# A change to a kernel

A Trainium2 kernel in raw Bass. Each change is traced through the code before it is run; then its result is given, and at the end why.

## The inputs

From the reference program:

~~~python
D_MODEL = 1024
BATCH = 1
SEQ = 256
DEPTH = 2
DEC_BATCH = 1
DEC_SEQ = 64
PAST_LEN = 256
CHUNK = 64
MLA_HEADS = 8
Q_RANK = 256
KV_RANK = 256
NOPE_DIM = 64
ROPE_DIM = 32
V_DIM = 64
ROPE_THETA = 10000.0
Q_BLOCK = 128
ATTN_SCALE = (NOPE_DIM + ROPE_DIM) ** -0.5
MLSTM_HEADS = 4
MLSTM_DH = 128
MLSTM_WIDTH = MLSTM_HEADS * MLSTM_DH
GMLP_GROUPS = 4
GMLP_DG = 128
GMLP_WIDTH = GMLP_GROUPS * GMLP_DG
GMLP_CHUNK = 128
BRANCH_WIDTH = 512
N_BRANCH = 3
N_EXPERTS = 16
N_GROUPS = 4
EXPERTS_PER_GROUP = N_EXPERTS // N_GROUPS
TOP_K = 2
D_EXPERT = 256
D_SHARED = 256
DN_ALPHA = (2 * DEPTH) ** 0.25
DN_BETA = (8 * DEPTH) ** -0.25
EPS = 1e-5
IN_SIZES = (Q_RANK, KV_RANK, ROPE_DIM, MLSTM_WIDTH, MLSTM_WIDTH, MLSTM_WIDTH,
            MLSTM_HEADS, MLSTM_HEADS, MLSTM_WIDTH, GMLP_WIDTH, GMLP_WIDTH, N_BRANCH * D_MODEL)
D_IN = sum(IN_SIZES)
FGATE_OFF = sum(IN_SIZES[:7])
kernel_name = 'streaming_hybrid_mla_mlstm_gmlp_moe'
~~~

The reference program's inputs, by name, type and shape:

~~~text
x_prompt: float32 [1, 256, 1024]
x_sample: float32 [1, 64, 1024]
cache_mla_ckv: float32 [2, 1, 256, 256]
cache_mla_krope: float32 [2, 1, 256, 32]
state_mlstm_c: float32 [2, 1, 4, 128, 128]
state_mlstm_n: float32 [2, 1, 4, 128]
state_mlstm_m: float32 [2, 1, 4]
w_in: float32 [2, 1024, 6696]
b_in: float32 [2, 6696]
q_norm_g: float32 [2, 256]
kv_norm_g: float32 [2, 256]
w_uq: float32 [2, 256, 768]
w_ukv: float32 [2, 256, 1024]
gmlp_ln_g: float32 [2, 512]
gmlp_ln_b: float32 [2, 512]
gmlp_ws: float32 [2, 4, 128, 128]
gmlp_bs: float32 [2, 4, 128]
w_branch: float32 [2, 3, 512, 1024]
w_out: float32 [2, 1024, 1024]
ln1_g: float32 [2, 1024]
ln1_b: float32 [2, 1024]
router_w: float32 [1024, 16]
router_b: float32 [16]
moe_w_gate: float32 [2, 16, 1024, 256]
moe_w_up: float32 [2, 16, 1024, 256]
moe_w_down: float32 [2, 16, 256, 1024]
shared_w_gate: float32 [2, 1024, 256]
shared_w_up: float32 [2, 1024, 256]
shared_w_down: float32 [2, 256, 1024]
ln2_g: float32 [2, 1024]
ln2_b: float32 [2, 1024]
~~~

## The kernel

This version passes the check below. Parts that the changes do not touch are left out, as marked.

~~~python
from contextlib import ExitStack
import concourse.bass as bass
import numpy as np
from concourse import mybir
F32, F16 = mybir.dt.float32, mybir.dt.float16
ALU = mybir.AluOpType
ACT = mybir.ActivationFunctionType
AXX = mybir.AxisListType.X
P = 128
DM, L = 1024, 2
TP, TS, PAST = 256, 64, 256
T = TP + TS
KD = DM // P
HEADS, NOPE, ROPE, VD, RANK = 8, 64, 32, 64, 256
MH, DH, CH = 4, 128, 64
NCH = T // CH
GW = 512
EXPERTS, GROUPS, PER_GROUP, DE = 16, 4, 4, 256
ALPHA = (2 * L) ** 0.25
# ... lines 20 to 28 left out
XS = 4.0
# ... lines 30 to 33 left out
SLOTS = 4
LEAD = 3
RAW = 8
BLK = 8 * P
# ... lines 38 to 42 left out
U0 = O0 + KD
D0 = U0 + 4 * (EXPERTS + 1)
D1 = D0 + EXPERTS + 1
NB = D1 + EXPERTS + 1
assert NB % SLOTS == 0 and MPER % SLOTS == 0 and APER % SLOTS == 0
C_FRONT, C_MLSTM, C_GATE = 0, 6, 22
C_QG, C_KVG, C_L1G, C_L1B, C_L2G, C_L2B, NPAR = 46, 48, 50, 58, 66, 74, 82
TILES = [(0, P), (P, P), (2 * P, TS)]
class Signal:
    def __init__(self, ctx, nc, name, per, before=0):
        self.sem, self.per, self.before = ctx.enter_context(nc.semaphore(name)), per, before
    def value(self, layer, n):
        return layer * self.per + (n + self.before)
def build_trunk(nc, d):
    with ExitStack() as ctx:
        def sb(name, shape, dt=F32):
            return ctx.enter_context(nc.sbuf_tensor(name, shape, dt))
        def sig(name, per, before=0):
            return Signal(ctx, nc, name, per, before)
        w32 = sb("w32", [P, RAW, BLK])
        whi = sb("whi", [P, SLOTS, BLK], F16)
        wlo = sb("wlo", [P, SLOTS, BLK], F16)
        xT = sb("xT", [P, KD * T])
        xhi = sb("xhi", [P, KD, T], F16)
        xlo = sb("xlo", [P, KD, T], F16)
        acc = sb("acc", [P, KD * T])
        ysq = sb("ysq", [P, 4, T])
# ... lines 70 to 93 left out
        mlo = arena_b[:, 4 * T:8 * T].bitcast(F16).rearrange("p (n t) -> p n t", t=T)
        par = sb("par", [P, L * NPAR])
# ... lines 96 to 101 stand in the diff
        m_init = sb("m_init", [MH, L])
        rw = sb("rw", [P, KD, EXPERTS])
# ... lines 104 to 110 left out
        ones_dm = sb("ones_dm", [P, P])
# ... lines 112 to 146 left out
        gu = sb("gu", [P, T])
# ... lines 148 to 155 left out
        hden = sb("hden", [P, T])
# ... lines 157 to 166 left out
        prob_t = ysq[:, :, :].rearrange("p a t -> p (a t)")[:, 0:6 * P].rearrange(
            "p (b i n) -> p b i n", b=2, i=3)
        mtmp = (gu, mo)
# ... lines 170 to 175 stand in the diff
        gate_hi, gate_lo = (f16_a[:, OT0 + GROUPS * (T + n * CAP):][:, 0:GROUPS * CAP] for n in range(2))
        gate32 = hout[0:EXPERTS, :]
        gt_hi = sb("gt_hi", [P, 3, EXPERTS], F16)
        gt_lo = sb("gt_lo", [P, 3, EXPERTS], F16)
        gm16 = sb("gm16", [P, 3, GROUPS], F16)
        place = sb("place", [P, 3, GROUPS])
        most = sb("most", [P, 1])
# ... lines 183 to 188 stand in the diff
        x_in2 = sig("x_in2", 0)
        par_in = sig("par_in", 0)
# ... lines 191 to 196 left out
        blk_done = sig("blk_done", NB)
        x_hi = sig("x_hi", 2 * KD, KD)
        x_split = sig("x_split", 2 * KD, KD)
# ... lines 200 to 251 left out
        m_hi = sig("m_hi", KD)
        m_lo = sig("m_lo", KD)
# ... lines 254 to 266 stand in the diff
        r_ps = sig("r_ps", 1)
        r_e = sig("r_e", 1)
# ... lines 269 to 284 left out
        yg_hi = sig("yg_hi", 2 * GROUPS)
        yg_lo = sig("yg_lo", 2 * GROUPS, 2)
        e_tanh = sig("e_tanh", EXPERTS)
        e_free = sig("e_free", EXPERTS, 2)
# ... lines 289 to 295 stand in the diff
        u_prod = sig("u_prod", 2 * (EXPERTS + 1))
        u_hi = sig("u_hi", 2 * (EXPERTS + 1))
# ... lines 298 to 301 left out
        def _(sp):
            H = KD // 2 * T
            sp.dma_start(xT[:, 0:H], d["x"][:, 0:H]).then_inc(x_in.sem, 16)
            sp.dma_start(xT[:, H:KD * T], d["x"][:, H:KD * T]).then_inc(x_in2.sem, 16)
# ... lines 306 to 308 left out
            for n in range(SLOTS):
                load(n)
                if n == 0:
                    sp.dma_start(par[:, :], d["par"]).then_inc(par_in.sem, 16)
            for dst, name in ((ident[:, :], "ident"), (mmask[:, :], "mmask"),
# ... lines 314 to 320 left out
                sp.dma_start(dst, d[name]).then_inc(consts_in.sem, 16)
            sp.dma_start(rb[:, :, :].rearrange("p a e -> p (a e)"),
                         d["rb"].partition_broadcast(P)).then_inc(consts_in.sem, 16)
            for n in range(SLOTS, L * NB):
                if n >= RAW:
# ... lines 326 to 332 stand in the diff
        @block.gpsimd
        def _(pool):
            nc.gpsimd.memset(ones[:, :], 1.0).then_inc(consts_set.sem, 1)
            nc.gpsimd.memset(ones_dm[:, :], 1.0 / DM).then_inc(consts_set.sem, 1)
# ... lines 337 to 340 left out
            for first in (num_ps, att_done, dc_ps, h_done, g_done, s_ps, sp_ps, o_lo, t_sb, stored,
                          m_used, yg_lo, e_free, e_prod, ot_ev):
                pool.sem_inc(first.sem, first.before)
            pool.wait_ge(consts_in.sem, 16 * N_CONST)
            G = nc.gpsimd
            for l in range(0, L):
# ... lines 347 to 359 left out
                pool.wait_ge(p_exp.sem, p_exp.value(l, 11))
# ... lines 361 to 374 stand in the diff
        @block.scalar
        def _(act):
            A = nc.scalar.activation
            def hi_at(l, n):
                n += l * NB
                if n < L * NB:
                    act.wait_ge(loaded[n % RAW].sem, 16 * (n // RAW + 1))
                    if n >= SLOTS:
# ... lines 383 to 415 stand in the diff
            for l in range(0, L):
                def hi_lead(g):
                    hi_at(l, g + LEAD)
                act.wait_ge(x_split.sem, x_split.value(l, 0))
# ... lines 420 to 426 left out
                    act.dma_start(dst, src).then_inc(layer_in.sem, 16)
# ... lines 428 to 437 stand in the diff
                    if g == 1:
# ... lines 439 to 441 left out
                        A(r_f[:, 3, :], r_f[:, 2, :], ACT.Ln, bias=1.0).then_inc(f_ln.sem, 1)
                    if g == 2:
                        act.wait_ge(layer_in.sem, layer_in.value(l, 96))
                        A(kv_hi[:, :, 0:PAST], cache.rearrange("p (k t) -> p k t", k=2), ACT.Copy,
                          scale=XS).then_inc(c_hi.sem, 1)
                    if g == 3:
                        act.wait_ge(z_ev.sem, z_ev.value(l, 3))
                        A(ysq[:, 0:2, :], zf[:, 1:3, :], ACT.Square).then_inc(sq_c.sem, 1)
                    if g == 5:
# ... lines 451 to 457 stand in the diff
                            A(rstd[:, k, :], bank[4 + k][:, 0:T], ACT.Ln, scale=DM / RANK,
                              bias=eps_col[:, 0:1])
# ... lines 460 to 499 left out
                for h in range(0, MH):
                    g0 = h * MPER + M0
                    def evac(step, dst, func, par_t, col, scale=UN):
                        act.wait_ge(blk_done.sem, blk_done.value(l, g0 + (step + 1)))
                        A(dst, bank[(M0 + step) % 4][:, 0:T], func, scale=scale,
                          bias=par_t[:, bass.ds(col, 1)]).then_inc(z_ev.sem, 1)
# ... lines 506 to 516 left out
                    for i, (t0, n) in enumerate(TILES):
                        a = A(dec_w[0:n, i, 0:n], mrow_m[0:n, bass.ds(h * T + t0, n)], ACT.Exp,
                              bias=cols[0:n, bass.ds(h + i * MH, 1)])
# ... lines 520 to 547 left out
                for hf in range(0, 2):
# ... lines 549 to 566 left out
                    def gate_tanh(j):
                        act.wait_ge(blk_done.sem, blk_done.value(l, g0 + (3 + j)))
                        A(gates[:, bass.ds((hf * 6 + (12 + j)) * T, T)],
                          bank[(A0 + 2 + j) % 4][:, 0:T], ACT.Tanh, scale=UN / 2,
                          bias=par_h[:, bass.ds(hf * 6 + (C_GATE + 12 + j), 1)]).then_inc(z_ev.sem, 1)
                    def exps(j):
# ... lines 573 to 577 left out
                        if j % 3 < 2:
                            A(prob[:, j % 2, 0:P], b[:, 0:P], ACT.Exp, scale=ATT_SCALE,
                              bias=sm[:, 2:3], accum_out=sm[:, 4:5])
                            A(prob[:, j % 2, P:3 * P], b[:, P:3 * P], ACT.Exp, scale=ATT_SCALE,
                              bias=sm[:, 3:4], accum_out=sm[:, 5:6]).then_inc(p_exp.sem, 1)
                        else:
                            A(prob[:, j % 2, 0:T], b[:, 0:T], ACT.Exp, scale=ATT_SCALE,
                              bias=sm[:, 2:3], accum_out=sm[:, 4:5]).then_inc(p_exp.sem, 1)
# ... lines 586 to 598 left out
                    def out_hi(p):
                        act.wait_ge(o_ps.sem, o_ps.value(l, hf * 6 + (3 * p + 3)))
                        A(br_hi[:, bass.ds((hf * 2 + p) * T, T)], bank[7][:, 0:T], ACT.Copy,
                          scale=XS).then_inc(o_hi.sem, 1)
# ... lines 603 to 614 left out
                for k in range(0, 3):
                    for j in range(4):
                        hi_at(l, k * 4 + (B0 + j + LEAD))
                for c in range(KD):
                    act.wait_ge(m_used.sem, m_used.value(l, 17 + c))
# ... lines 620 to 634 stand in the diff
                    for n in range(3 * j, 3 * j + 3):
                        act.wait_ge(xt_ps.sem, xt_ps.value(l, n + 1))
                        A(x_tok[:, n * 512:(n + 1) * 512], bank[4 + n % 3][:, :], ACT.Copy
                          ).then_inc(xt_ev.sem, 1)
                act.wait_ge(r_ps.sem, r_ps.value(l, 1))
# ... lines 640 to 646 stand in the diff
                    act.wait_ge(blk_done.sem, blk_done.value(l, U0 + 2 * f + 1))
                    A(ht[:, :], bank[UPB[2 * f]][:, 0:T], ACT.Tanh, scale=UN / 2).then_inc(u_tanh.sem, 1)
                def shared_hi(f):
                    act.wait_ge(u_prod.sem, u_prod.value(l, f + 1))
                    A(hhi[:, f * T:(f + 1) * T], h2[:, :], ACT.Copy, scale=UN * UN * XS / 2
                      ).then_inc(u_hi.sem, 1)
                shared_tanh(0)
                for j in range(1, 4):
# ... lines 655 to 660 stand in the diff
                def expert_hi(e, W, h0):
                    g0 = e * 4 + (U0 + 4)
                    for f in range(2):
# ... lines 664 to 666 left out
                        act.wait_ge(blk_done.sem, blk_done.value(l, g0 + (2 * f + 1)))
# ... lines 668 to 671 left out
                        A(hhi[:, bass.ds((e * 2 + f) * W + h0, W)], h2[:, 0:W], ACT.Copy,
                          scale=UN * UN * XS / (2 * GS)).then_inc(u_hi.sem, 1)
# ... lines 674 to 732 left out
                with act.Else():
# ... lines 734 to 755 left out
                    for i in range(0, 3):
                        for j in range(4):
# ... lines 758 to 766 stand in the diff
            def lo_at(l, n):
                n += l * NB
                if n < L * NB:
                    dve.wait_ge(hi_done.sem, n + 1)
                    V.scalar_tensor_tensor(wlo[:, n % SLOTS, :], w32[:, n % RAW, :], WS,
# ... lines 772 to 831 stand in the diff
                V.tensor_copy(m_at[:, 5:6], m_init[:, bass.ds(l, 1)])
# ... lines 833 to 836 left out
                V.tensor_tensor_scan(r_b, scan_keep[:, :], r_f[:, 0, :], 0.0, ALU.mult, ALU.add)
                dve.drain()
# ... lines 839 to 845 stand in the diff
                                       ).then_inc(c_lo.sem, 1)
# ... lines 847 to 865 left out
                V.tensor_tensor(chunks(r_x[:, 1, 0:TP]), chunks(r_x[:, 0, 0:TP]), m_p, ALU.add)
                V.tensor_scalar(r_x[:, 1, TP:T], r_x[:, 0, TP:T], m_at[:, 5:6], None, ALU.add)
                V.tensor_tensor(r_x[:, 2, :], r_x[:, 0, :], r_b, ALU.subtract)
# ... lines 869 to 876 stand in the diff
                dve.drain()
                V.tensor_tensor(kr[:, PAST:KEYS], kr_t[:, 0, :], kr_t[:, 1, :], ALU.add
                                ).then_inc(kr_done.sem, 1)
                def tok_out(b, dst2, dst1, row, last):
                    V.scalar_tensor_tensor(dst2, bank[b][:, 0:2 * P].rearrange("p (i n) -> p i n", i=2),
                                           UN, row.unsqueeze(1).broadcast_to([P, 2, P]), ALU.mult,
                                           ALU.add)
# ... lines 884 to 890 stand in the diff
                            V.tensor_tensor(znorm[:, 2 * k:2 * k + 2, :], zf[:, 1 + 2 * k:3 + 2 * k, :],
                                            rstd[:, k:k + 1, :].broadcast_to([P, 2, T]), ALU.mult
                                            ).then_inc(z_norm.sem, 1)
                    dve.wait_ge(blk_done.sem, blk_done.value(l, 7 + i))
# ... lines 895 to 900 left out
                V.scalar_tensor_tensor(cq_lo[:, 1, :], znorm[:, 1, :], par_x[:, C_QG + 1:C_QG + 2],
                                       cq_hi[:, 1, :], ALU.mult, ALU.subtract).then_inc(c_lo.sem, 1)
# ... lines 903 to 906 left out
                V.scalar_tensor_tensor(kv_lo[:, 1, PAST:KEYS], znorm[:, 3, :],
                                       par_x[:, C_KVG + 1:C_KVG + 2], kv_hi[:, 1, PAST:KEYS], ALU.mult,
                                       ALU.subtract).then_inc(c_lo.sem, 1)
# ... lines 910 to 1076 left out
                for k in range(0, 3):
                    for j in range(4):
                        lo_at(l, k * 4 + (B0 + j + LEAD))
                        dve.wait_ge(blk_done.sem, blk_done.value(l, k * 4 + (B0 + j + 1)))
                        dve.wait_ge(acc_zero.sem, acc_zero.value(l, 1))
                        dve.wait_ge(z_ev.sem, z_ev.value(l, 54))
                        for i in range(2):
# ... lines 1084 to 1088 left out
                            V.tensor_tensor(acc[:, c * T:(c + 1) * T], acc[:, c * T:(c + 1) * T],
                                            mtmp[c % 2][:, :], ALU.add).then_inc(m_used.sem, 1)
                for c in range(KD):
                    dve.wait_ge(m_hi.sem, m_hi.value(l, c + 1))
                    V.scalar_tensor_tensor(mlo[:, c, :], acc[:, c * T:(c + 1) * T], UN * XS / 2,
                                           mhi[:, c, :], ALU.mult, ALU.subtract).then_inc(m_lo.sem, 1)
                dve.wait_ge(rw_h.sem, rw_h.value(l, 1))
                V.scalar_tensor_tensor(rw_lo[:, :, :], rw[:, :, :], WS, rw_hi[:, :, :], ALU.mult,
                                       ALU.subtract).then_inc(rw_l.sem, 1)
                for c in range(KD):
                    lo_lead(O0 + c)
# ... lines 1100 to 1109 stand in the diff
                dve.wait_ge(r_e.sem, r_e.value(l, 1))
                S, SB, SM, EQ, KY, O1, O2 = range(1, 8)
                V.tensor_scalar(rt[:, S], rt[:, 0], 1.0, None, ALU.add)
# ... lines 1113 to 1206 left out
                V.scalar_tensor_tensor(gt_lo[:, :, :], rt[:, 7], GS, gt_hi[:, :, :], ALU.mult,
                                       ALU.subtract).then_inc(gt_l.sem, 1)
# ... lines 1209 to 1212 left out
                def expert_lo(e, W):
                    g0 = e * 4 + (U0 + 4)
                    for f in range(2):
                        lo_at(l, g0 + (2 * f + LEAD))
                        lo_at(l, g0 + (2 * f + 1 + LEAD))
# ... lines 1218 to 1225 stand in the diff
                    shared_lo()
                    dve.wait_ge(g_hi.sem, g_hi.value(l, 1))
                    V.tensor_tensor(gate_lo[0:EXPERTS, :], bank[4][0:EXPERTS, :], gate_hi[0:EXPERTS, :],
                                    ALU.subtract).then_inc(g_lo.sem, 1)
# ... lines 1230 to 1233 left out
                    for ee in range(0, EXPERTS // 2):
                        for e2 in range(2):
# ... lines 1236 to 1256 left out
                            V.scalar_tensor_tensor(hlo[:, bass.ds(e * W2 + H0, W2)], h2[:, 0:W2],
                                                   UN * UN * XS / (2 * GS),
                                                   hhi[:, bass.ds(e * W2 + H0, W2)], ALU.mult,
                                                   ALU.subtract).then_inc(e_lo.sem, 1)
# ... lines 1261 to 1273 left out
                    for g in range(GROUPS):
                        for j in range(4):
# ... lines 1276 to 1281 stand in the diff
                with dve.Else():
                    dve.sem_inc(yg_lo.sem, 2 * GROUPS)
                    for s_ in (e_free, e_prod, e_lo):
                        dve.sem_inc(s_.sem, EXPERTS)
                    shared_lo()
                    dve.wait_ge(g_hi.sem, g_hi.value(l, 1))
                    V.tensor_tensor(gate_lo[0:EXPERTS, 0:T], gate32[:, :], gate_hi[0:EXPERTS, 0:T],
                                    ALU.subtract).then_inc(g_lo.sem, 1)
# ... lines 1290 to 1296 left out
                    dve.wait_ge(blk_done.sem, blk_done.value(l, D1))
                    half_out(0)
                    for i in range(0, 3):
                        for j in range(4):
# ... lines 1301 to 1306 stand in the diff
        @block.tensor
        def _(pe):
            M = nc.tensor.matmul
# ... lines 1310 to 1318 left out
            def x_rhs(part, k):
                return (xlo if part else xhi)[:, k, :]
            def ready(l, n):
                pe.wait_ge(lo_done.sem, lo_done.value(l, n + 1))
            def z_block(l, n, s, b):
                ready(l, n)
                group(bank[b][:, 0:T], range(8), s, x_rhs).then_inc(blk_done.sem, 1)
            def tok_block(l, n, s, b):
                ready(l, n)
                for i, (t0, m) in enumerate(TILES):
                    j = 0
                    for k in range(KD):
                        for x, w in ((xhi, whi), (xhi, wlo), (xlo, whi)):
                            ins = M(bank[b][0:m, i * P:(i + 1) * P], x[:, k, t0:t0 + m],
                                    w[:, s, k * P:(k + 1) * P], start=(j == 0), stop=(j == 3 * KD - 1))
# ... lines 1334 to 1349 stand in the diff
                    pe.wait_ge(z_ev.sem, z_ev.value(l, n))
# ... lines 1351 to 1367 stand in the diff
                        pe.wait_ge(consts_in.sem, 16 * N_CONST)
                        pe.wait_ge(r_exp.sem, r_exp.value(l, 1))
# ... lines 1370 to 1384 left out
                for h in range(0, MH):
# ... lines 1386 to 1418 left out
                    for num, b in ((True, bank[4]), (False, bank[5])):
                        for i, (t0, n) in enumerate(TILES):
                            M(b[:, t0:t0 + n], v_tok[0:n, i, :] if num else ones[0:n, :],
                              att[0:n, i, 0:n], start=True, stop=False)
                            for j, (c, st) in enumerate(((1, 0), (2, 1), (3, 2), (4, 4))):
                                if t0 <= c * CH < t0 + n:
                                    last = (c + 1) * CH == t0 + n
# ... lines 1426 to 1536 left out
                for k in range(0, 3):
# ... lines 1538 to 1540 left out
                    for j in range(4):
# ... lines 1542 to 1548 left out
                        a.then_inc(blk_done.sem, 1)
                for c in range(KD):
                    ready(l, O0 + c)
                    if c >= 4:
                        pe.wait_ge(y_done.sem, y_done.value(l, c - 3))
                    for k in range(KD):
                        if c == 0:
                            pe.wait_ge(m_lo.sem, m_lo.value(l, k + 1))
                        for w, m in ((whi, mhi), (whi, mlo), (wlo, mhi)):
                            a = M(bank[(O0 + c) % 4][:, 0:T], w[:, (O0 + c) % SLOTS, k * P:(k + 1) * P],
                                  m[:, k, :], start=(k == 0 and w is whi and m is mhi),
# ... lines 1560 to 1565 stand in the diff
                ready(l, U0)
                for k in range(KD):
                    pe.wait_ge(x_split.sem, x_split.value(l, k + 1))
# ... lines 1569 to 1577 left out
                    if k == KD - 1:
                        u0.then_inc(blk_done.sem, 1)
                a.then_inc(r_ps.sem, 1)
                for j in range(4):
# ... lines 1582 to 1593 left out
                    for n in range(3 * j, 3 * j + 3):
                        part, half, t0 = n // 6, n // 3 % 2, min(n % 3 * P, T - P)
# ... lines 1596 to 1629 left out
                with pe.If(fits):
# ... lines 1631 to 1674 left out
                    def group_down(g, g2, hf):
# ... lines 1676 to 1678 left out
                        pe.wait_ge(ot_ev.sem, ot_ev.value(l, GROUPS))
                        if hf:
                            pe.wait_ge(y_done.sem, y_done.value(l, KD + 4))
                        pe.wait_ge(yg_lo.sem, yg_lo.value(l, g + (4 * hf - 1)))
                        for q in range(4):
                            n = (D0, D1)[hf] + 1 + q
                            ready(l, g * 4 + n)
                            for kt in range(2):
                                for w, h_ in ((whi, hhi), (wlo, hhi), (whi, hlo)):
                                    a = M(b[:, :], h_[:, bass.ds(g * (8 * CAP) + ((2 * q + kt) * CAP + H0),
                                                                 CAP)],
                                          w[:, n % SLOTS, kt * 512:(kt + 1) * 512],
                                          start=(q == 0 and kt == 0 and w is whi and h_ is hhi),
                                          stop=(q == 3 and kt == 1 and h_ is hlo))
# ... lines 1693 to 1705 stand in the diff
                    for gg in range(0, GROUPS // 2):
# ... lines 1707 to 1709 left out
                    pe.wait_ge(y_done.sem, y_done.value(l, KD + 2))
# ... lines 1711 to 1715 left out
                with pe.Else():
                    pe.sem_inc(xg_ps.sem, 20)
                    pe.sem_inc(ot_ps.sem, GROUPS)
# ... lines 1719 to 1735 left out
                    with pe.Fori(0, 3) as i:
                        for j in range(4):
                            down(l, i * 4 + (D0 + 1 + j), (D0 + 1 + j) % SLOTS, half0, i * 4 + (1 + j),
# ... lines 1739 to 1745 stand in the diff
                        for j in range(4):
                            down(l, i * 4 + (D1 + 1 + j), (D1 + 1 + j) % SLOTS, half1, i * 4 + (1 + j),
# ... lines 1748 to 1755 stand in the diff
    out = np.zeros((L, NB, P, BLK), np.float32)
# ... lines 1757 to 1759 left out
    cq, ckv, kr, q, k, v, gi, gf, go, gu, gv, gt = (int(n) for n in zin)
# ... lines 1761 to 1777 left out
    for hf in range(2):
        for n in range(6):
            z[A0 + APER * hf + 2 + n] = gts[12 + 6 * hf + n]
    par = np.zeros((P, L, NPAR), np.float32)
# ... lines 1782 to 1800 left out
        for hf in range(2):
# ... lines 1802 to 1857 left out
    w, par, rows = _blocks(inp)
# ... lines 1859 to 1888 left out
~~~

## The check

Each version is built for the chip and then run in the instruction-level simulator with its race detector on. The run must end, and the outputs must be finite and agree with the reference within bounds. A version can fail by a data race, a semaphore race, a deadlock, NaN or inf, wrong values, a read of memory that it has not written, or a refusal by the build. The simulator fills memory that was never written with NaN and refuses most reads of bytes that still belong to an earlier tile.

## Change 1, to the kernel above

~~~diff
--- before.py
+++ after.py
@@ -96,6 +96,7 @@
         par_c = sb("par_c", [P, NPAR])
         par_h = sb("par_h", [P, NPAR])
         par_x = sb("par_x", [P, NPAR])
+        par_a = sb("par_a", [P, NPAR])
         rows = sb("rows", [P, 4 * GW])
         ws_t = sb("ws_t", [P, 4 * P])
         c_init = sb("c_init", [P, MH * (DH + 1)])
@@ -170,6 +171,7 @@
         mu = mu_var[:, 0:2 * T].rearrange("p (n t) -> p n t", t=T)
         var = mu_var[:, 2 * T:4 * T].rearrange("p (n t) -> p n t", t=T)
         ln_r = q_in
+        y_pair = (gu[:, :], hden[:, :])
         rt = sb("rt", [P, 10, 3, EXPERTS])
         rp = sb("rp", [P, 3 * GROUPS, 6])
         rg = sb("rg", [P, 8, 3, GROUPS])
@@ -183,6 +185,7 @@
         most_i = sb("most_i", [P, 1], mybir.dt.int32)
         ht, h1, h2 = mq, mk, mo
         bank = [ctx.enter_context(nc.psum_tensor(f"bank{i}", [P, 512], F32)) for i in range(8)]
+        SQ1 = KD - 2
         loaded = [sig(f"loaded{s}", 0) for s in range(RAW)]
         consts_in = sig("consts_in", 0)
         x_in = sig("x_in", 0)
@@ -254,13 +257,15 @@
         acc_pre = sig("acc_pre", 2)
         y_done = sig("y_done", 2 * KD)
         y_sq = sig("y_sq", 2 * KD)
-        y_sum = sig("y_sum", 2)
-        sq_sum = sig("sq_sum", 2 * (KD - 2))
-        y_sub = sig("y_sub", 2 * (KD - 1))
+        y_sum = sig("y_sum", 4)
+        sq_sum = sig("sq_sum", SQ1 + 3)
+        y_sub = sig("y_sub", 2 * KD)
         ln_ps = sig("ln_ps", 2)
         ln_mu = sig("ln_mu", 2)
+        ln_musq = sig("ln_musq", 2)
         ln_var = sig("ln_var", 2)
         ln_std = sig("ln_std", 2)
+        x_res = sig("x_res", 1)
         ln_t = sig("ln_t", 2 * KD)
         rw_h = sig("rw_h", 1)
         rw_l = sig("rw_l", 1)
@@ -289,7 +294,7 @@
         e_prod = sig("e_prod", EXPERTS, 2)
         e_hi = sig("e_hi", EXPERTS)
         e_lo = sig("e_lo", EXPERTS)
-        sums = sig("sums", 2)
+        sums = sig("sums", 8)
         gb_ps = sig("gb_ps", EXPERTS)
         u_tanh = sig("u_tanh", 2 * (EXPERTS + 1))
         u_free = sig("u_free", 2 * (EXPERTS + 1))
@@ -326,7 +331,7 @@
                     sp.wait_ge(lo_done.sem, n - RAW + 1)
                 load(n)
             for c in range(2, KD + 1, 2):
-                sp.wait_ge(x_split.sem, x_split.value(L, c - KD))
+                sp.wait_ge(x_hi.sem, x_hi.value(L, c - KD))
                 sp.dma_start(d["y"][:, (c - 2) * T:c * T], xT[:, (c - 2) * T:c * T]
                              ).then_inc(stored.sem, 16)
             sp.wait_ge(stored.sem, stored.value(L, 16 * 4))
@@ -361,14 +366,14 @@
                 some = eps_col[:, 0:1].broadcast_to([P, KD * T])
                 G.tensor_tensor(acc[:, :], some, some, ALU.subtract).then_inc(acc_zero.sem, 1)
                 for k in range(2):
-                    for c in range(1, KD - 1):
+                    for c in range(1, (KD - 1, 4)[k]):
                         pool.wait_ge(y_sq.sem, y_sq.value(l, KD * k + c + 1))
                         if c > 1:
-                            pool.wait_ge(sq_sum.sem, sq_sum.value(l, (KD - 2) * k + c - 1))
+                            pool.wait_ge(sq_sum.sem, sq_sum.value(l, SQ1 * k + c - 1))
                         G.tensor_tensor(var[:, 1, :], ysq[:, 0, :] if c == 1 else var[:, 1, :],
                                         ysq[:, c % 4, :], ALU.add).then_inc(sq_sum.sem, 1)
                     pool.wait_ge(ln_mu.sem, ln_mu.value(l, k + 1))
-                    for c in range(1, KD):
+                    for c in range(KD):
                         G.tensor_tensor(acc[:, c * T:(c + 1) * T], acc[:, c * T:(c + 1) * T],
                                         mu[:, 0, :], ALU.subtract).then_inc(y_sub.sem, 1)
         N_SET = 6
@@ -383,33 +388,32 @@
                         act.wait_ge(blk_done.sem, n + 1 - SLOTS)
                     A(whi[:, n % SLOTS, :], w32[:, n % RAW, :], ACT.Copy, scale=WS
                       ).then_inc(hi_done.sem, 1)
-            def ln_scalar(l, k, gain, bias):
+            def ln_scalar(l, k, bias):
                 act.wait_ge(ln_ps.sem, ln_ps.value(l, k + 1))
-                A(mu[:, 0, :], bank[4 + 2 * k][:, 0:T], ACT.Copy)
-                A(mu[:, 1, :], bank[4 + 2 * k][:, 0:T], ACT.Square).then_inc(ln_mu.sem, 1)
+                A(mu[:, 1, :], bank[4 + 2 * k][:, 0:T], ACT.Square).then_inc(ln_musq.sem, 1)
                 act.wait_ge(ln_var.sem, ln_var.value(l, k + 1))
                 A(var[:, 1, :], var[:, 0, :], ACT.Ln, bias=eps_col[:, 0:1])
                 act.drain()
                 A(ln_r[:, :], var[:, 1, :], ACT.Exp, scale=-0.5).then_inc(ln_std.sem, 1)
                 for c in range(KD):
                     act.wait_ge(ln_t.sem, ln_t.value(l, KD * k + c + 1))
-                    if c % 2 == 0:
-                        A(xT[:, c * T:(c + 1) * T], acc[:, c * T:(c + 1) * T], ACT.Identity,
-                          scale=par_c[:, gain + c:gain + c + 1], bias=par_c[:, bias + c:bias + c + 1])
-                    A(xhi[:, c, :], acc[:, c * T:(c + 1) * T], ACT.Identity,
-                      scale=par_x[:, gain + c:gain + c + 1],
-                      bias=par_x[:, bias + c:bias + c + 1]).then_inc(x_hi.sem, 1)
+                    if l == L - 1 and k == 1:
+                        A(xT[:, c * T:(c + 1) * T], xT[:, c * T:(c + 1) * T], ACT.Identity,
+                          bias=par_c[:, bias + c:bias + c + 1]).then_inc(x_hi.sem, 1)
+                    else:
+                        A(xhi[:, c, :], xT[:, c * T:(c + 1) * T], ACT.Identity,
+                          bias=par_x[:, bias + c:bias + c + 1]).then_inc(x_hi.sem, 1)
             def square(l, k, c):
                 act.wait_ge(y_done.sem, y_done.value(l, KD * k + c + 1))
                 if c >= 4:
-                    act.wait_ge(sq_sum.sem, sq_sum.value(l, (KD - 2) * k + max(1, c - 4)))
+                    act.wait_ge(sq_sum.sem, sq_sum.value(l, SQ1 * k + max(1, c - 4)))
                 A(ysq[:, c % 4, :], acc[:, c * T:(c + 1) * T], ACT.Square).then_inc(y_sq.sem, 1)
             act.wait_ge(x_in.sem, 16)
             for c in range(KD):
                 if c == KD // 2:
                     act.wait_ge(x_in2.sem, 16)
                 A(xhi[:, c, :], xT[:, c * T:(c + 1) * T], ACT.Copy, scale=XS).then_inc(x_hi.sem, 1)
-            for n in range(LEAD):
+            for n in range(LEAD + 1):
                 hi_at(0, n)
             act.wait_ge(consts_set.sem, N_SET)
             act.wait_ge(par_in.sem, 16)
@@ -428,10 +432,11 @@
                 layer_par = par[:, bass.ds(l * NPAR, NPAR)]
                 A(par_c[:, :], layer_par, ACT.Copy)
                 A(par_h[:, :], layer_par, ACT.Copy, scale=0.5)
+                A(par_a[:, :], layer_par, ACT.Copy, scale=ALPHA)
                 A(par_x[:, :], layer_par, ACT.Copy, scale=XS).then_inc(pars.sem, 1)
                 act.wait_ge(pars.sem, pars.value(l, 1))
                 for g in range(6):
-                    hi_lead(g)
+                    hi_lead(g + 1)
                     act.wait_ge(blk_done.sem, blk_done.value(l, g + 1))
                     A(zf[:, g, :], bank[g % 4][:, 0:T], ACT.Identity, scale=UN,
                       bias=par_c[:, C_FRONT + g:C_FRONT + g + 1]).then_inc(z_ev.sem, 1)
@@ -451,7 +456,14 @@
                         act.wait_ge(z_ev.sem, z_ev.value(l, 5))
                         A(ysq[:, 2:4, :], zf[:, 3:5, :], ACT.Square).then_inc(sq_c.sem, 1)
                 for i in range(4):
-                    hi_lead(6 + i)
+                    if i < 3:
+                        hi_lead(7 + i)
+                    if l:
+                        for c in range(2 * i, 2 * i + 2):
+                            a = A(xT[:, c * T:(c + 1) * T], xT[:, c * T:(c + 1) * T], ACT.Identity,
+                                  scale=1 / XS, bias=par[:, (l - 1) * NPAR + C_L2B + c:][:, 0:1])
+                        if i == 3:
+                            a.then_inc(x_res.sem, 1)
                     if i == 1:
                         for k in range(2):
                             act.wait_ge(rms_ps.sem, rms_ps.value(l, k + 1))
@@ -620,15 +632,16 @@
                     A(mhi[:, c, :], acc[:, c * T:(c + 1) * T], ACT.Copy, scale=UN * XS / 2
                       ).then_inc(m_hi.sem, 1)
                 act.wait_ge(m_lo.sem, m_lo.value(l, KD))
+                if l:
+                    act.wait_ge(x_res.sem, x_res.value(l - 1, 1))
                 A(acc[:, :], xT[:, :], ACT.Copy, scale=ALPHA).then_inc(acc_pre.sem, 1)
                 act.wait_ge(stored.sem, stored.value(l, 16 * (4 + 2 * MH)))
                 A(rw_hi[:, :, :], rw[:, :, :], ACT.Copy, scale=WS).then_inc(rw_h.sem, 1)
                 for c in range(KD):
                     hi_lead(O0 + c)
                     square(l, 0, c)
-                ln_scalar(l, 0, C_L1G, C_L1B)
-                act.wait_ge(x_split.sem, x_split.value(l, KD))
-                A(acc[:, :], xT[:, :], ACT.Copy, scale=ALPHA).then_inc(acc_pre.sem, 1)
+                hi_lead(U0)
+                ln_scalar(l, 0, C_L1B)
                 UPB = [(U0 + j) % 4 for j in range(4)]
                 UE = 2 * (EXPERTS + 1)
                 def x_tokens(j):
@@ -640,7 +653,6 @@
                 for i, b in enumerate((4, 5, 7)):
                     a = A(rt[:, 0, i, :], bank[b][:, i * EXPERTS:(i + 1) * EXPERTS], ACT.Exp, scale=-UN)
                 a.then_inc(r_e.sem, 1)
-                hi_lead(U0)
                 hi_lead(U0 + 1)
                 x_tokens(0)
                 def shared_tanh(f):
@@ -655,6 +667,10 @@
                     x_tokens(j)
                     if j < 3:
                         hi_lead(U0 + 1 + j)
+                for c in range(KD):
+                    a = A(acc[:, c * T:(c + 1) * T], xT[:, c * T:(c + 1) * T], ACT.Identity,
+                          scale=ALPHA / XS, bias=par_a[:, C_L1B + c:C_L1B + c + 1])
+                a.then_inc(acc_pre.sem, 1)
                 act.wait_ge(g_sel.sem, g_sel.value(l, 1))
                 act.wait_ge(most_set.sem, most_set.value(l, 1))
                 A(gt_hi[:, :, :], rt[:, 7], ACT.Copy, scale=GS).then_inc(gt_h.sem, 1)
@@ -758,9 +774,10 @@
                             hi_at(l, i * 4 + (D1 + 1 + j + LEAD))
                     for j in range(4):
                         hi_lead(D1 + 13 + j)
+                hi_at(l, NB + LEAD)
                 for c in range(4, KD):
                     square(l, 1, c)
-                ln_scalar(l, 1, C_L2G, C_L2B)
+                ln_scalar(l, 1, C_L2B)
         @block.vector
         def _(dve):
             V = nc.vector
@@ -772,60 +789,69 @@
                                            whi[:, n % SLOTS, :], ALU.mult, ALU.subtract
                                            ).then_inc(lo_done.sem, 1)
             def ln_vector(l, k, gain, bias):
-                dve.wait_ge(ln_mu.sem, ln_mu.value(l, k + 1))
+                last = l == L - 1 and k == 1
+                par_g = par_c if last else par_x
+                dve.wait_ge(ln_ps.sem, ln_ps.value(l, k + 1))
+                V.tensor_copy(mu[:, 0, :], bank[4 + 2 * k][:, 0:T]).then_inc(ln_mu.sem, 1)
+                dve.wait_ge(ln_musq.sem, ln_musq.value(l, k + 1))
                 V.tensor_tensor(var[:, 0, :], bank[5 + 2 * k][:, 0:T], mu[:, 1, :], ALU.subtract)
                 dve.drain()
                 V.tensor_scalar(var[:, 0, :], var[:, 0, :], 0.0, None, ALU.max).then_inc(ln_var.sem, 1)
-                y = [acc[:, c * T:(c + 1) * T] for c in range(KD)]
-                V.tensor_tensor(y[0], y[0], mu[:, 0, :], ALU.subtract)
-                dve.drain()
                 dve.wait_ge(ln_std.sem, ln_std.value(l, k + 1))
+                def scaled(c):
+                    dve.wait_ge(y_sub.sem, y_sub.value(l, KD * k + c + 1))
+                    V.scalar_tensor_tensor(xT[:, c * T:(c + 1) * T], acc[:, c * T:(c + 1) * T],
+                                           par_g[:, gain + c:gain + c + 1], ln_r[:, :], ALU.mult, ALU.mult
+                                           ).then_inc(ln_t.sem, 1)
                 def split(c):
-                    if c % 2:
-                        dve.drain()
                     dve.wait_ge(x_hi.sem, x_hi.value(l, KD * k + c + 1))
-                    V.scalar_tensor_tensor(xlo[:, c, :], xT[:, c * T:(c + 1) * T], XS, xhi[:, c, :],
-                                           ALU.mult, ALU.subtract).then_inc(x_split.sem, 1)
+                    V.scalar_tensor_tensor(xlo[:, c, :], xT[:, c * T:(c + 1) * T],
+                                           par_x[:, bias + c:bias + c + 1], xhi[:, c, :],
+                                           ALU.add, ALU.subtract).then_inc(x_split.sem, 1)
                 for c in range(KD):
-                    if c:
-                        dve.wait_ge(y_sub.sem, y_sub.value(l, (KD - 1) * k + c))
-                    V.tensor_tensor(y[c], y[c], ln_r[:, :], ALU.mult).then_inc(ln_t.sem, 1)
-                    if c % 2:
-                        dve.drain()
-                        V.tensor_scalar(xT[:, c * T:(c + 1) * T], y[c], par_c[:, gain + c:gain + c + 1],
-                                        par_c[:, bias + c:bias + c + 1], ALU.mult, ALU.add)
-                    if c:
-                        split(c - 1)
-                split(KD - 1)
+                    scaled(c)
+                    if last:
+                        continue
+                    if c == 1:
+                        split(0)
+                    elif c > 2:
+                        split(c - 2)
+                if not last:
+                    split(KD - 2)
+                    split(KD - 1)
             def residual(l, k, c, b):
                 V.scalar_tensor_tensor(acc[:, c * T:(c + 1) * T], bank[b][:, 0:T], UN,
                                        acc[:, c * T:(c + 1) * T], ALU.mult, ALU.add
                                        ).then_inc(y_done.sem, 1)
-                if 0 < c < KD - 1:
+                if 0 < c < (KD - 1, 4)[k]:
                     dve.drain()
                     a = V.tensor_tensor(var[:, 0, :], acc[:, 0:T] if c == 1 else var[:, 0, :],
                                         acc[:, c * T:(c + 1) * T], ALU.add)
-                if c == KD - 2:
+                if c == (KD - 2, 3)[k]:
                     a.then_inc(y_sum.sem, 1)
+                if k == 1 and c in (5, 7):
+                    dve.drain()
+                    V.tensor_tensor(y_pair[c // 6], acc[:, (c - 1) * T:c * T], acc[:, c * T:(c + 1) * T],
+                                    ALU.add).then_inc(y_sum.sem, 1)
             for c in range(KD):
                 dve.wait_ge(x_hi.sem, c + 1)
                 V.scalar_tensor_tensor(xlo[:, c, :], xT[:, c * T:(c + 1) * T], XS, xhi[:, c, :],
                                        ALU.mult, ALU.subtract).then_inc(x_split.sem, 1)
-            for n in range(LEAD):
+            for n in range(LEAD + 1):
                 lo_at(0, n)
             dve.wait_ge(consts_set.sem, N_SET)
             for l in range(0, L):
                 def lo_lead(g):
                     n = g + LEAD
                     lo_at(l, n)
-                lo_lead(0)
+                lo_lead(1)
                 dve.wait_ge(z_ev.sem, z_ev.value(l, 1))
                 V.tensor_copy(r_f[:, 0, :], zf[32:32 + MH, 0, :])
                 dve.drain()
                 V.scalar_tensor_tensor(r_f[:, 1, :], r_f[:, 0, :], -1.0, r_f[:, 0, :], ALU.mult, ALU.max
                                        ).then_inc(f_abs.sem, 1)
-                lo_lead(1)
                 lo_lead(2)
+                lo_lead(3)
                 dve.wait_ge(consts_in.sem, 16 * N_CONST)
                 dve.wait_ge(stored.sem, stored.value(l, 0))
                 V.tensor_scalar(scan_drop, scan_keep[:, :], -1.0, -NEG, ALU.add, ALU.mult)
@@ -839,7 +865,7 @@
                 V.tensor_tensor(r_a, zf[0:MH, 0, :], r_b, ALU.subtract)
                 dve.drain()
                 V.tensor_tensor_scan(r_m, scan_drop, r_a, 0.0, ALU.add, ALU.max)
-                lo_lead(3)
+                lo_lead(4)
                 dve.wait_ge(c_hi.sem, c_hi.value(l, 1))
                 V.scalar_tensor_tensor(kv_lo[:, :, 0:PAST], cache.rearrange("p (k t) -> p k t", k=2),
                                        XS, kv_hi[:, :, 0:PAST], ALU.mult, ALU.subtract
@@ -869,8 +895,8 @@
                 V.tensor_tensor(chunks(r_x[:, 3, :]), chunks(r_a),
                                 chunks(r_x[:, 0, :])[:, :, CH - 1:CH].broadcast_to([MH, NCH, CH]),
                                 ALU.add).then_inc(r_arg.sem, 1)
-                lo_lead(4)
                 lo_lead(5)
+                lo_lead(6)
                 dve.wait_ge(z_ev.sem, z_ev.value(l, 6))
                 V.tensor_tensor(kr_t[:, 0, :], zf[0:ROPE, 5, :], cosT[0:ROPE, :], ALU.mult)
                 V.tensor_tensor(kr_t[:, 1, :], zf[ROPE:2 * ROPE, 5, :], sinT[ROPE:2 * ROPE, :], ALU.mult)
@@ -884,7 +910,8 @@
                     V.scalar_tensor_tensor(dst1, bank[b][0:TS, 2 * P:3 * P], UN, row[0:TS, :],
                                            ALU.mult, ALU.add).then_inc(last.sem, 1)
                 for i in range(4):
-                    lo_lead(6 + i)
+                    if i < 3:
+                        lo_lead(7 + i)
                     if i == 1:
                         for k in range(2):
                             dve.wait_ge(rms_std.sem, rms_std.value(l, k + 1))
@@ -1100,10 +1127,10 @@
                     dve.wait_ge(acc_pre.sem, acc_pre.value(l, 1))
                     dve.wait_ge(blk_done.sem, blk_done.value(l, O0 + c + 1))
                     residual(l, 0, c, (O0 + c) % 4)
+                lo_lead(U0)
                 ln_vector(l, 0, C_L1G, C_L1B)
                 UPB = [(U0 + j) % 4 for j in range(4)]
                 UE = 2 * (EXPERTS + 1)
-                lo_lead(U0)
                 V.memset(gate_hi, 0.0)
                 V.memset(gate_lo, 0.0)
                 V.memset(one_hot[:, GROUPS * 3 * CAP:], 0.0)
@@ -1218,8 +1245,8 @@
                         hidden(e * 2 + (2 + f), g0 + (2 * f + 2), f, W, (e * 2 + f) * W + H0, e + 1)
                 def half_out(hf):
                     dve.wait_ge(acc_pre.sem, acc_pre.value(l, 2))
-                    dve.wait_ge(sums.sem, sums.value(l, hf + 1))
                     for c in range(4):
+                        dve.wait_ge(sums.sem, sums.value(l, 4 * hf + c + 1))
                         residual(l, 1, 4 * hf + c, ((0, 1, 2, 3), (4, 5, 0, 1))[hf][c])
                 fits = dve.value_load(most_i[0:1, 0:1]) < CAP + 1
                 with dve.If(fits):
@@ -1276,6 +1303,7 @@
                             lo_lead(D1 + 3 + 4 * g + j - LEAD)
                         group_out(g, g % 2, 1)
                     lo_lead(NB - 1)
+                    lo_at(l, NB + LEAD)
                     for s_ in (u_free, u_prod, u_lo):
                         dve.sem_inc(s_.sem, 2 * EXPERTS)
                     half_out(1)
@@ -1301,6 +1329,7 @@
                             lo_at(l, i * 4 + (D1 + 1 + j + LEAD))
                     for j in range(4):
                         lo_lead(D1 + 13 + j)
+                    lo_at(l, NB + LEAD)
                     dve.wait_ge(blk_done.sem, blk_done.value(l, NB))
                     half_out(1)
                 ln_vector(l, 1, C_L2G, C_L2B)
@@ -1334,16 +1363,27 @@
                             j += 1
                 ins.then_inc(blk_done.sem, 1)
             def stats(l, k):
-                last = slice((KD - 1) * T, KD * T)
+                b_sum, b_sq = bank[4 + 2 * k][:, 0:T], bank[5 + 2 * k][:, 0:T]
                 pe.wait_ge(y_sum.sem, y_sum.value(l, k + 1))
-                M(bank[4 + 2 * k][:, 0:T], ones_dm[:, :], var[:, 0, :], start=True, stop=False)
-                pe.wait_ge(sq_sum.sem, sq_sum.value(l, (k + 1) * (KD - 2)))
-                M(bank[5 + 2 * k][:, 0:T], ones_dm[:, :], var[:, 1, :], start=True, stop=False)
-                pe.wait_ge(y_done.sem, y_done.value(l, (k + 1) * KD))
-                M(bank[4 + 2 * k][:, 0:T], ones_dm[:, :], acc[:, last], start=False, stop=True)
-                pe.wait_ge(y_sq.sem, y_sq.value(l, (k + 1) * KD))
-                M(bank[5 + 2 * k][:, 0:T], ones_dm[:, :], ysq[:, (KD - 1) % 4, :], start=False, stop=True
-                  ).then_inc(ln_ps.sem, 1)
+                M(b_sum, ones_dm[:, :], var[:, 0, :], start=True, stop=False)
+                pe.wait_ge(sq_sum.sem, sq_sum.value(l, (SQ1, SQ1 + 3)[k]))
+                M(b_sq, ones_dm[:, :], var[:, 1, :], start=True, stop=False)
+            def stats_last(l, k):
+                b_sum, b_sq = bank[4 + 2 * k][:, 0:T], bank[5 + 2 * k][:, 0:T]
+                def add_square(c, stop=False):
+                    pe.wait_ge(y_sq.sem, y_sq.value(l, KD * k + c + 1))
+                    return M(b_sq, ones_dm[:, :], ysq[:, c % 4, :], start=False, stop=stop)
+                if k == 0:
+                    pe.wait_ge(y_done.sem, y_done.value(l, KD))
+                    M(b_sum, ones_dm[:, :], acc[:, (KD - 1) * T:KD * T], start=False, stop=True)
+                else:
+                    for n in range(2):
+                        add_square(4 + 2 * n)
+                        if n == 0:
+                            add_square(5)
+                        pe.wait_ge(y_sum.sem, y_sum.value(l, 3 + n))
+                        M(b_sum, ones_dm[:, :], y_pair[n], start=False, stop=(n == 1))
+                add_square(KD - 1, True).then_inc(ln_ps.sem, 1)
             pe.wait_ge(consts_set.sem, N_SET)
             for l in range(0, L):
                 def z_wait(n):
@@ -1351,17 +1391,22 @@
                 for g in range(6):
                     if g >= 4:
                         z_wait(g - 3)
-                    if g:
+                    if g and not (l and g < 3):
                         z_block(l, g, g % SLOTS, g % 4)
                         continue
-                    ready(l, 0)
+                    if g:
+                        continue
+                    together = 3 if l else 1
+                    ready(l, together - 1)
                     for k in range(KD):
                         pe.wait_ge(x_split.sem, x_split.value(l, k + 1 - KD))
-                        for w, part in ((whi, 0), (whi, 1), (wlo, 0)):
-                            a = M(bank[0][:, 0:T], w[:, 0, k * P:(k + 1) * P], x_rhs(part, k),
-                                  start=(k == 0 and w is whi and part == 0),
-                                  stop=(k == KD - 1 and w is wlo))
-                    a.then_inc(blk_done.sem, 1)
+                        for n in range(together):
+                            for w, part in ((whi, 0), (whi, 1), (wlo, 0)):
+                                a = M(bank[n][:, 0:T], w[:, n, k * P:(k + 1) * P], x_rhs(part, k),
+                                      start=(k == 0 and w is whi and part == 0),
+                                      stop=(k == KD - 1 and w is wlo))
+                            if k == KD - 1:
+                                a.then_inc(blk_done.sem, 1)
                 for i in range(4):
                     g = 6 + i
                     if i == 3:
@@ -1560,6 +1605,7 @@
                                   stop=(k == KD - 1 and w is wlo))
                     a.then_inc(blk_done.sem, 1)
                 stats(l, 0)
+                stats_last(l, 0)
                 UPB = [(U0 + j) % 4 for j in range(4)]
                 EYE, LE, ONE = (mats16[:, n, :] for n in range(3))
                 pe.wait_ge(rw_l.sem, rw_l.value(l, 1))
@@ -1693,13 +1739,16 @@
                             a.then_inc(blk_done.sem, 1)
                     def scatter(hf, banks):
                         for g in range(GROUPS):
+                            if g == GROUPS - 1 and hf:
+                                stats(l, 1)
                             pe.wait_ge(yg_lo.sem, yg_lo.value(l, 4 * hf + g + 1))
                             for i, b in enumerate(banks):
                                 for y in (y_hi, y_lo):
                                     a = M(bank[b][:, 0:T], y[:, g * 512 + i * P:g * 512 + (i + 1) * P],
                                           slot_tok[:, g * T:(g + 1) * T], start=False,
                                           stop=(g == GROUPS - 1 and y is y_lo))
-                        a.then_inc(sums.sem, 1)
+                                if g == GROUPS - 1:
+                                    a.then_inc(sums.sem, 1)
                     pe.wait_ge(u_lo.sem, u_lo.value(l, 2))
                     pe.wait_ge(e_free.sem, e_free.value(l, EXPERTS))
                     down(l, D0, D0 % SLOTS, half0, 0, True, False)
@@ -1739,7 +1788,7 @@
                                  False, False)
                     for j in range(4):
                         down(l, D0 + 13 + j, (D0 + 13 + j) % SLOTS, half0, 13 + j, False, j == 3)
-                    pe.sem_inc(sums.sem, 1)
+                    pe.sem_inc(sums.sem, 4)
                     pe.wait_ge(y_done.sem, y_done.value(l, KD + 2))
                     down(l, D1, D1 % SLOTS, half1, 0, True, False)
                     with pe.Fori(0, 3) as i:
@@ -1748,8 +1797,9 @@
                                  False, False)
                     for j in range(4):
                         down(l, D1 + 13 + j, (D1 + 13 + j) % SLOTS, half1, 13 + j, False, j == 3)
-                    pe.sem_inc(sums.sem, 1)
-                stats(l, 1)
+                    pe.sem_inc(sums.sem, 4)
+                    stats(l, 1)
+                stats_last(l, 1)
 def _blocks(inp):
     def kt(w):
         return w.reshape(-1, P, w.shape[1]).transpose(1, 0, 2)
~~~

### Trace

1. Hunks in order:
- `par_a` [P,82] F32 added.
- `y_pair` names `gu` and `hden`; `SQ1` = 6.
- Signals: `y_sum` 4, `sq_sum` 9, `y_sub` 16, `sums` 8 per layer; `ln_musq` and `x_res` new.
- SP stores wait `x_hi` instead of `x_split`.
- Pool: k=1 adds only c=1..3; subtracts all eight chunks.
- ACT: `ln_scalar` loses the mean copy and squares the bank; `xT` holds the scaled, bias-free value; weight lead grows by one; `x_res` rewrites `xT`; second `acc_pre` moves behind `x_tokens`.
- DVE: `ln_vector` copies the mean out of `bank[4 + 2 * k]`; `scaled`/`split` rewritten; pair sums; lead shifted.
- PE: `stats` split in two, layer 1 blocks 0..2 interleaved, `sums` incremented per bank.

2. Store counts. `x_hi` has per 16, before 8. ACT gives 8 at the start and 16 per layer, 40 in all. The last norm starts at 32. SP waits `x_hi.value(L, c - KD)` = 32+8+c-8 = 32+c, so c=2 waits for 34, chunks 0 and 1. In the last norm each increment sits on the in-place `xT` write itself, so the store reads finished data.

3. Values. `scaled` writes acc·gain·rstd with gain from `par_x`, thus XS times the gained norm. `xhi` adds XS·bias, and `split` computes xT + XS·bias - xhi. Both agree. The residual uses ALPHA/XS·xT + ALPHA·bias, which is ALPHA·x. In layer 1 `scale=1 / XS` with the raw bias from `par[:, (l - 1) * NPAR + C_L2B + c:]` restores x. The final norm uses `par_c` throughout. All consistent.

4. Does the in-place restore of `xT` meet DVE's last `split` reads? ACT waits `x_split.value(l, 0)` at the layer top, 24 for l=1. The count is 8 initial + 8 + 8 = 24, so every split of layer 0 is done. `x_res.value(l - 1, 1)` = 1 for l=1, given once by i=3 on an in-order queue. The last norm gives no `x_split`, and no printed wait follows that needs it.

5. `split` order by hand: c=1 gives split(0), c=2 none, c=3 split(1), c=7 split(5), then 6 and 7. Each `split` waits `x_hi`, which ACT gives after `ln_t` of that chunk; the same-engine read of `xT` therefore stands behind a semaphore, as the Trainium skill's VectorE page asks, not behind the pipeline flush.

6. Statistics counts. Pool k=0: c=1..6, six; k=1: c=1..3, three; total 9 = SQ1+3. `square` with k=1: c=4 waits SQ1+1, the add that read slots 0 and 1; c=6 waits SQ1+2; c=7 waits SQ1+3. `y_sum`: k=0 c=6 gives 1, k=1 c=3 gives 2, c=5 gives 3, c=7 gives 4; `y_pair[c // 6]` is index 0 then 1. PE adds squares 4, 5, 6, 7 and sums var + pair 0 + pair 1. Each chunk occurs once. `stop` falls on the last matmul of each bank.

7. May `gu` and `hden` hold anything live then? The printed uses are the merge temporaries and mLSTM; aliases in left-out lines are not visible. PE reads them before `ln_ps`, and the next layer comes later. Nothing printed contradicts it.

8. Early `stats(l, 1)` in `scatter`, at g=3 of hf=1, opens banks 6 and 7 before `yg_lo` of group 3 is awaited. Could that overwrite an unread group output? The bank `b` of `group_down` is left out. Its wait `y_done.value(l, KD + 4)` for hf=1 frees half 0's banks 2 and 3, which suggests those are the target; half 1 itself uses 4, 5, 0, 1. No fault can be rested on unseen lines.

9. `sums`: four banks times two halves make 8. In the other branch `pe.sem_inc(sums.sem, 4)` twice also makes 8. DVE reads bank 0 after its increment while PE writes bank 1, so banks differ.

10. Weight lead. Initial blocks 0..3 fit `SLOTS` = 4. `hi_lead(g + 1)` at g=0 is block 4 and waits `blk_done` 1; PE block 0 needs only block 0 ready (block 2 in layer 1), so no cycle. ACT leads run 1..6 then 7..9, DVE likewise. At the layer's end `hi_at(l, NB + LEAD)` waits `blk_done` NB, which PE reaches without DVE's `half_out(1)`. In layer 1, `ready(2)` is met by the previous lead, and banks 0..2 were evacuated before `x_split` could rise.

11. `acc` for `acc_pre` 2: ACT has awaited all eight `ln_t`, hence DVE's reads and Pool's `y_sub` writes are over. DVE's k=1 residual awaits `acc_pre.value(l, 2)`. `par_a` is written before `pars`, which ACT awaits.

12. The mean. DVE: `dve.wait_ge(ln_ps.sem, ln_ps.value(l, k + 1))`, then `V.tensor_copy(mu[:, 0, :], bank[4 + 2 * k][:, 0:T]).then_inc(ln_mu.sem, 1)`. ACT: `act.wait_ge(ln_ps.sem, ln_ps.value(l, k + 1))`, then `A(mu[:, 1, :], bank[4 + 2 * k][:, 0:T], ACT.Square).then_inc(ln_musq.sem, 1)`. What orders the two reads? `ln_musq` is awaited by DVE only after its copy, and ACT awaits neither `ln_mu` nor anything else of DVE. Both are released by the same PE increment, for k=0 on bank 4 and for k=1 on bank 6, all 128 partitions, 320 columns. Before the change both reads sat on ACT.

13. Is read against read harmless? The Trainium skill's PSUM page says no: ScalarE read with VectorE read on one bank and quadrant raises PSUM_COLLISION and mostly returns wrong data; it wants such pairs guarded by bank. The SBUF destinations `mu[:, 0]` and `mu[:, 1]` are disjoint, so no byte race exists. The DVE read of `bank[5 + 2 * k]` follows `ln_musq` and is harmless.

14. Pool's `y_sub` waits `ln_mu`, after DVE's copy; its writes to `acc` follow PE's and ACT's reads through `ln_ps`. `mu[:, 0]` for k=1 is rewritten only after DVE saw the y_sub of k=0. These close.

15. Weighing: arithmetic, counts and lead all hold. The one unordered pair is the simultaneous ACT and DVE read of bank 4 (then 6), met first in layer 0's first norm on every ordinary schedule. What stays open is whether the checker flags two reads of one bank. The hidden bank of `group_down` is a weaker risk. The forecast is a PSUM bank conflict.

Verdict before the run: it fails with a data race (chance of passing: 42 in 100).

### Result

The version failed with a data race.

~~~text
PsumBankConflict: PSUM bank conflict (core 0): DVE READ(bank4) and the earlier Activation READ(bank4) both use PSUM bank 4, partitions 0-31, and nothing orders them: the earlier instruction is Activation instruction #296 and engine DVE is only synchronized with Activation instructions through #295.
Prior Instruction I-1565 : ACT Activation wait:S[ln_ps]>=1 out=[dt.float32@mu_var_set+320:[[1280, 128], [1, 320]]] in=[dt.float32@bank4_set:[[512, 128], [1, 320]], 0, 1, 0] func=ActivationFunctionType.Square  update:S[ln_musq]++1
Current Instruction I-5101 : DVE TensorCopy wait:S[ln_ps]>=1 out=[dt.float32@mu_var_set:[[1280, 128], [1, 320]]] in=[dt.float32@bank4_set:[[512, 128], [1, 320]]]  update:S[ln_mu]++1
~~~

## Trying a fix

Steps 12 and 13 found it. DVE instruction I-5101, the TensorCopy giving `ln_mu`, and ACT instruction I-1565, the Square giving `ln_musq`, both wait only for `ln_ps` and read bank 4. ACT must await `ln_mu`; this orders bank 6 too.

~~~diff
--- before.py
+++ after.py
@@ -391,4 +391,5 @@
             def ln_scalar(l, k, bias):
                 act.wait_ge(ln_ps.sem, ln_ps.value(l, k + 1))
+                act.wait_ge(ln_mu.sem, ln_mu.value(l, k + 1))
                 A(mu[:, 1, :], bank[4 + 2 * k][:, 0:T], ACT.Square).then_inc(ln_musq.sem, 1)
                 act.wait_ge(ln_var.sem, ln_var.value(l, k + 1))
~~~

The Square now starts after DVE's copy has finished, in both norms. DVE gives `ln_mu` after awaiting only `ln_ps`, so no cycle arises; its preceding `lo_lead(U0)` is fed by ACT before `ln_scalar`. The next `ln_mu` increment follows `ln_musq`, so it cannot race with the wait. What remains is a second fault hidden by the early stop: likely candidates are the early `stats(l, 1)` in banks 6 and 7, and the reuse of `gu` and `hden`. Chance of passing: 77 in 100.

The patched version passed the check.

The run confirms that ordering the two reads clears the check in both norms; the patched version was not run on a chip. It cures the fault: Square starts only after DVE's copy. The overlap of the two reads is given up, and DVE's read of `bank[5 + 2 * k]` follows both, as it did before the patch. The second fault that the try named as remaining did not appear in the check. Another place would be Square's operand, `mu[:, 0, :]` in SBUF behind the same wait, which leaves DVE the bank's one reader in the norm.

## Why change 1 failed

Two engines may not use one PSUM bank and quadrant at once, reads against reads included; the rule is in the message and on the Trainium skill's PSUM page. Before the change ACT made both reads in queue order. A shared wait on PE's increment orders neither read against the other.

The fault can strike on a chip too: the page reports a hardware error and mostly wrong data for colliding ScalarE and VectorE reads.

The trace in hindsight. The forecast was right, and by the real cause. Step 12 found the pair and its missing order; step 13 supplied the rule. The result settles step 15's doubt whether two reads of one bank are flagged: they are.

A sentence of step 12 is false as worded: "ACT awaits neither `ln_mu` nor anything else of DVE". In `ln_scalar` ACT awaits `ln_var` and `ln_t`, both from DVE, though only after Square. The step's conclusion stands, since neither wait orders Square against the copy.

Step 7 also counts mLSTM among the printed uses of `gu` and `hden`, but apart from `y_pair` the printed kernel lines only define `hden`, and use `gu` only in `mtmp`, for the merge. Steps 7 and 8 rested on left-out lines; the patched version keeps `y_pair` and the early `stats(l, 1)`, and its check passed.

To carry over. When a change moves one of two accesses of a PSUM bank and quadrant to another engine, two reads included, check that semaphore waits order the two; a shared wait on the producing matmul does not.
